# A change to a kernel

A Trainium2 kernel in raw Bass. Each change is traced through the code before it is run; then its result is given, and at the end why.

## The inputs

From the reference program:

~~~python
D_MODEL = 1024
BATCH = 1
SEQ = 512
DEPTH = 2
DEC_BATCH = 8
DEC_SEQ = 4
PAST_LEN = 256
PAGE_SIZE = 128
N_EVEN = (DEPTH + 1) // 2
N_ODD = DEPTH // 2
RET_HEADS = 4
RET_DK = 128
RET_DV = 128
RET_CHUNK = 128
RET_THETA = 10000.0
SG_GROUPS = 4
SG_CH = 128
SG_CHUNK = 128
RET_W = RET_HEADS * RET_DK
SG_W = SG_GROUPS * SG_CH
EVEN_IN = 4 * RET_W + 2 * SG_W
EVEN_OUT = RET_HEADS * RET_DV + SG_W
NSA_HEADS = 16
NSA_KV = 4
HEAD_DIM = D_MODEL // NSA_HEADS
NSA_REP = NSA_HEADS // NSA_KV
NSA_Q_W = NSA_HEADS * HEAD_DIM
NSA_KV_W = 6 * NSA_KV * HEAD_DIM
ODD_IN = NSA_Q_W + NSA_KV_W + 3 * NSA_HEADS
CMP_LEN = 32
CMP_STRIDE = 16
SEL_BLK = 64
SEL_TOPK = 16
SEL_QBLK = 64
WINDOW = 512
WIN_BLK = 128
ROPE_DIM = HEAD_DIM // 4
ROPE_THETA = 500000.0
ATTN_SCALE = HEAD_DIM ** -0.5
D_FF = ((8 * D_MODEL // 3 + 127) // 128) * 128
CONV_W = 3
EPS = 1e-6
NEG = -1e30
FORCE = 1e9
kernel_name = 'retnet_gmlp_nsa_convffn_hybrid_step'
~~~

The reference program's inputs, by name, type and shape:

~~~text
x_prompt: float32 [1, 512, 1024]
x_sample: float32 [8, 4, 1024]
state_ret: float32 [1, 8, 4, 128, 128]
cache_cmp: float32 [1, 20, 128, 2, 4, 64]
cache_sel: float32 [1, 20, 128, 2, 4, 64]
state_win: float32 [1, 8, 256, 2, 4, 64]
state_ffn: float32 [2, 8, 2, 5632]
page_table: int32 [8, 2]
norm_mix_pre: float32 [2, 1024]
norm_mix_post: float32 [2, 1024]
norm_ffn_pre: float32 [2, 1024]
norm_ffn_post: float32 [2, 1024]
e_w_in: float32 [1, 1024, 3072]
e_w_out: float32 [1, 1024, 1024]
e_sg_ln_g: float32 [1, 512]
e_sg_ln_b: float32 [1, 512]
e_sg_w: float32 [1, 4, 128, 128]
e_sg_b: float32 [1, 4, 128]
o_w_in: float32 [1, 1024, 2608]
o_w_out: float32 [1, 1024, 1024]
o_pe_k: float32 [1, 32, 64]
o_pe_v: float32 [1, 32, 64]
o_phi_k: float32 [1, 32, 64, 64]
o_phi_v: float32 [1, 32, 64, 64]
f_w_in: float32 [2, 1024, 5632]
f_conv_w: float32 [2, 3, 5632]
f_conv_b: float32 [2, 5632]
f_w_out: float32 [2, 2816, 1024]
~~~

## The kernel

This version passes the check below. Parts that the changes do not touch are left out, as marked.

~~~python
from contextlib import ExitStack
import numpy as np
import concourse.bass as bass
from concourse import mybir
F32 = mybir.dt.float32
F32R = mybir.dt.float32r
ALU = mybir.AluOpType
ACT = mybir.ActivationFunctionType
AX_X = mybir.AxisListType.X
P = 128
D = 1024
DC = D // P
SEQ, DB, DS = 512, 8, 4
NS = DB * DS
T = NS + SEQ
TH = T // 2
TQ = T // 4
NT = 1 + SEQ // P
RH, DK = 4, 128
FF = 2816
FH = FF // P // 2
G, R, HD = 4, 4, 64
PAST, PAGE = 256, 128
NPG = PAST // PAGE
# ... lines 25 to 103 left out
        for half in range(2):
# ... lines 105 to 117 left out
UNITS = unit_plan()
FIRST_CHUNK = [sum(u[3] for u in UNITS[:n]) for n in range(len(UNITS) + 1)]
E_IN, E_OUT, F0 = 0, 12, 16
FFN_UNITS = 2 * (FH + DC)
O_IN = F0 + FFN_UNITS
O_OUT, O_GATES = O_IN + 11, O_IN + 6
# ... lines 124 to 129 left out
class Order:
    def __init__(self, eng, chain):
        self.eng, self.chain, self.count, self.last = eng, chain, {}, None
    def __call__(self, ins, sem=None):
        sem = self.chain if sem is None else sem
        self.count[id(sem)] = self.count.get(id(sem), 0) + 1
        ins.then_inc(sem, 1)
        self.last = (sem, self.count[id(sem)])
    def wait(self):
        self.eng.wait_ge(*self.last)
def build_program(nc, a, o):
    with ExitStack() as ctx:
        sems = {}
        def sem(name):
            if name not in sems:
                sems[name] = ctx.enter_context(nc.semaphore(name))
            return sems[name]
        place = {"at": 16512}
        def sb(name, shape, dt=F32, at=None):
            size = int(np.prod(shape[1:])) * 4
            size = (size + 31) // 32 * 32
            off = place["at"] if at is None else at
            assert off + size <= nc.sbuf_usable_end, (name, off, size)
            t = nc.alloc_sbuf_tensor_at(name, shape, dt, offset=off)
            if at is None:
                place["at"] = off + size
            return t
        xT = sb("xT", [P, DC, T])
# ... lines 158 to 164 left out
        mean_d, mean_k = sb("mean_d", [P, 32]), sb("mean_k", [P, RH, 32])
        eps, pool_mark = sb("eps", [P, 1]), sb("pool_mark", [1, 1])
        root_probe = sb("root_probe", [P, 1])
        gains = sb("gains", [P, DC, 8])
# ... lines 169 to 171 left out
        rq, rr = sb("rq", [P, TQ]), sb("rr", [P, TQ])
        R0 = place["at"]
        y = sb("y", [P, DC, T])
        aH, aL = sb("aH", [P, FH, T], F32R), sb("aL", [P, FH, T], F32R)
        UW = DB * 6 + 2 + SEQ
        CW = UW - 2
        up = [sb("up0", [P, 2, UW]), sb("up1", [P, 2, UW])]
        conv = sb("conv", [P, 2, CW])
        gated = sb("gated", [P, T])
# ... lines 181 to 184 left out
        rows_out = sb("rows_out", [64, FH * P])
        tail = sb("tail", [P, 2, 64])
# ... lines 187 to 192 stand in the diff
        silu_g, uT = sb("silu_g", [P, RH, T]), sb("uT", [P, RH, T])
        kN, qd = sb("kN", [P, RH, P]), sb("qd", [P, RH, P])
# ... lines 195 to 245 left out
        xsO = sb("xsO", [P, DC, NS], at=R0 + 87808)
# ... lines 247 to 267 left out
        gemm = [ctx.enter_context(nc.psum_tensor(f"gemm{n}", [P, 2, 512], F32)) for n in range(2)]
        misc = ctx.enter_context(nc.psum_tensor("misc", [P, 4, 512], F32))
        b4, b5, b6, b7 = (misc[:, n, :] for n in range(4))
        scratch = nc.dram_tensor("gate_scratch", (NS, 16, 3), F32).ap()
        POOLED = (1, 3, 5)
        def chunk_added(eng, post, m):
            if m in POOLED:
                eng.wait_ge(x_pooled, POOLED_AFTER + len(POOLED) * post + POOLED.index(m) + 1)
            else:
                eng.wait_ge(x_ready, (DC - len(POOLED)) * post + m + 1 - sum(k < m for k in POOLED))
        def token_bank(u, t):
            return gemm[(FIRST_CHUNK[u] + t - 1) % 2][:, (t - 1) // 2, :]
        def halves(ap):
            return ap.rearrange("p (a b) -> p a b", a=2)
# ... lines 282 to 285 left out
        gemm_done = sem("gemm_done")
        evacuated = [sem("evacuated0"), sem("evacuated1")]
        phase = sem("phase")
        h_hi, h_ready, ht_ready = sem("h_hi"), sem("h_ready"), sem("ht_ready")
        sq_ready, sq_used = sem("sq_ready"), sem("sq_used")
        root_ready, rec_ready, rstd_ready = sem("root_ready"), sem("rec_ready"), sem("rstd_ready")
        x_ready, y_scaled = sem("x_ready"), sem("y_scaled")
# ... lines 293 to 296 left out
        x_pooled, POOLED_AFTER = consts, 3
        xt_turned, xt_ready, gain_ready = sem("xt_turned"), sem("xt_ready"), sem("gain_ready")
        part_done, PARTS_AFTER = ident_in, 16
# ... lines 300 to 305 stand in the diff
        cmp_done, cmp_ev, vct_turned = sem("cmp_done"), sem("cmp_ev"), sem("vct_turned")
        e_in = sem("e_in")
        gate_turned, gate_ready, gates_s, gates_sev = sem("gate_turned"), sem("gate_ready"), sem("gates_s"), sem("gates_sev")
        ln_var, ln_root, svn_ready = sem("ln_var"), sem("ln_root"), sem("svn_ready")
        swapped, roped = sem("swapped"), sem("roped")
# ... lines 311 to 318 left out
        ret_ready, mixed, mix_ready = sem("ret_ready"), sem("mixed"), sem("mix_ready")
# ... lines 320 to 323 left out
        tail_set, tail_turned, tail_ev, rows_stored = sem("tail_set"), sem("tail_turned"), sem("tail_ev"), sem("rows_stored")
# ... lines 325 to 348 left out
        RS = misc[:, 1:3, 0:TH]
# ... lines 350 to 352 left out
        def meet(eng, order, n):
            order(eng.drain(), phase)
            if eng is nc.gpsimd:
                eng.wait_ge(phase, N_BAR * (n + 1))
        PAGES_AT = {3: (0,), 4: (1,), 5: (2,), 6: (3, 4), 7: (5, 6)}
# ... lines 358 to 363 stand in the diff
            j, g2 = z // 2, z % 2
            half = slice(64 * g2, 64 * g2 + 64)
            src = gemm[1][half, :, :].rearrange("p a (b j g r n) -> p (a b) j g r n", b=4, j=2, g=2, n=DS)
# ... lines 367 to 412 left out
        landed, total = [], [0, 0]
# ... lines 414 to 428 left out
        def _(sp):
# ... lines 430 to 463 left out
            for u in range(F0):
                if u == E_OUT + 3:
# ... lines 466 to 468 left out
                    for z, phi in enumerate((phiK, phiV)):
                        src = a[("o_phi_k", "o_phi_v")[z]][0].rearrange("(t l) d e -> l d t e", l=2)
# ... lines 471 to 504 left out
        def _(pe):
            order = Order(pe, pe_c)
            def turn(out, in_, sem_=None, k=P, base=0):
# ... lines 508 to 536 left out
            def token_products(u, k, t):
                ts, at = tile_start(t), (k % 4) * 512
                wh, wl = wH[:, u % 2, at:at + 512], wL[:, u % 2, at:at + 512]
                xh, xl = hH[:, k, ts:ts + P], hL[:, k, ts:ts + P]
                for part, (x, w) in enumerate(((xh, wh), (xh, wl), (xl, wh))):
                    ins = pe.matmul(token_bank(u, t), x, w, start=(k == 0 and part == 0), stop=(k == DC - 1 and part == 2))
                return ins
            def turn_in(n):
# ... lines 545 to 554 left out
                for t in range(4):
                    if z < R:
                        src = qN[:, t + 1, (j * R + z) * P:(j * R + z + 1) * P]
                    else:
                        src = kvN[:, t + 1, (2 * (z - 3)) * 256 + j * P:(2 * (z - 3)) * 256 + (j + 1) * P]
# ... lines 560 to 564 left out
            def sample_products(u, xs):
# ... lines 566 to 568 left out
                if parts_before(u) in (0, 1, 4, 5):
                    pe.wait_ge(xs_ready, XS_AFTER + (part + 2 if u >= O_IN else 1))
# ... lines 571 to 574 left out
            def token_unit(u, xs, fill=None):
                part, c0 = token_part(u), FIRST_CHUNK[u]
                ks = range(4 * part, 4 * part + 4)
# ... lines 578 to 583 left out
                if fill is not None:
                    for t in range(3, 5):
                        take_bank(c0 + t - 1, True)
                    for k in ks:
                        pe.wait_ge(h_ready, DC * fill + k + 1)
# ... lines 589 to 597 left out
                            turn_normal(2 * k + 3)
                        if k == 2:
# ... lines 600 to 605 stand in the diff
                    for k in ks:
                        ins = token_products(u, k, t)
# ... lines 608 to 616 left out
            def first_pair(u, fill):
# ... lines 618 to 620 left out
                for k in range(DC):
                    pe.wait_ge(h_ready, DC * fill + k + 1)
                    for j in range(2):
# ... lines 624 to 629 left out
                        if k == DC - 1:
                            order(ins, gemm_done)
# ... lines 632 to 651 stand in the diff
                    ins = pe.matmul(misc[:, 1 + q // 2, (q % 2) * TQ:(q % 2 + 1) * TQ], spread[:, q, :], rr[:, :],
                                    start=True, stop=True)
                order(ins, rstd_ready)
            def stay_busy(count, bank=None):
                for _ in range(count):
                    pe.matmul((b7 if bank is None else bank)[:, 0:P], ident[:, :], ident[:, :], start=True, stop=True)
# ... lines 658 to 677 left out
            def turn_normal(dc):
# ... lines 679 to 682 left out
                elif dc >= 3:
                    pe.wait_ge(h_ready, dc - 2)
# ... lines 685 to 793 left out
            last = FIRST_CHUNK[E_OUT] - 1
# ... lines 795 to 815 left out
            def turn_pages(first):
                if first == DB * NPG - 2:
                    pe.wait_ge(pe_in_land, 32)
                    for z in range(2):
                        turn(b7[:, 16 * z:16 * z + CL // 2], pe_in[:, z, :], pe_turned, k=CL // 2)
                pe.wait_ge(paired, first // 2 + 1)
                for n in (first, first + 1):
                    if n >= 2:
                        pe.wait_ge(page_ev, n - 1)
                    for g in range(G):
                        turn(misc[:, 1 + n % 2, g * P:(g + 1) * P], pairs[:, (n // 2) % 2, n % 2, g, :], page_turned if g == 3 else None)
            def compress(z, l0, l1):
                if z == l0 == 0:
                    pe.wait_ge(page_ev, DB * NPG)
                    pe.wait_ge(pe_ev, 1)
                    pe.wait_ge(phi_in, 16 + PHI_LOADS)
                if z and l0 == 0:
                    last = FIRST_CHUNK[F0] - 1
                    pe.wait_ge(evacuated[1], last // 2 + 1)
                out = gemm[1][:, 0, 0:NBLK] if z else b7[:, 0:NBLK]
                for l in range(l0, l1):
                    for g2 in range(2):
                        ins = pe.matmul(out[64 * g2:64 * g2 + 64, :], (phiK, phiV)[z][:, l, :], cT[:, z, l % 8, g2, :, l // 8:l // 8 + NCS],
                                        start=(l == 0), stop=(l == CL // 2 - 1))
                if l0 < l1 == CL // 2:
                    order(ins, cmp_done)
# ... lines 842 to 846 left out
            def project_out(first, fill, n):
                for i in range(4):
                    unit(first + i)
                    for j in range(2):
# ... lines 851 to 855 left out
                        if 2 * i + j:
                            square_sum(n, 2 * i + j - 1, sqm)
                    if not fill and i == 2:
# ... lines 859 to 871 stand in the diff
                if e:
                    pe.wait_ge(tail_ev, e + 1)
                turn(b7[0:64, 0:P], tail[:, e % 2, :], tail_turned)
            def ffn_product(weight_slot, chunk, j, nk, xh, xl):
                width, (count, odd) = P if nk == FH else 256, chunk
                pe.wait_ge(evacuated[odd], count)
# ... lines 878 to 884 left out
                ins.then_inc(gemm_done, 1)
            def ffn(layer, fill, n):
                first = F0 if layer == 0 else F1
                for half in range(2):
# ... lines 889 to 905 left out
                    with pe.Fori(0, FH // 2) as t:
                        for z in range(2):
                            i = 1 + z
                            pe.wait_ge(lo_ready, t * 2 + (u0 + i + 1))
                            for j in range(2):
                                odd = (c0 + j) % 2
                                if j:
                                    pe.wait_ge(tail_set, t * 2 + (e0 + i))
                                    pe.wait_ge(tail_ev, t * 2 + (e0 + i))
                                ffn_product((u0 + i) % 2, (t * 2 + ((c0 + 2 * i + j) // 2), odd), j, DC, hH, hL)
                            turn(b7[0:64, 0:P], tail[:, (e0 + i - 1) % 2, :]).then_inc(tail_turned, 1)
# ... lines 917 to 925 left out
                    with pe.Fori(0, DC // 2 - 1) as t:
                        for z in range(2):
                            m = 2 + z
# ... lines 929 to 941 stand in the diff
            compress(0, 2, 9)
            for m in range(DC):
                square_sum(2, m, sqm)
                compress(0, min(9 + m, CL // 2), min(10 + m, CL // 2))
            compress(1, 0, 4)
# ... lines 947 to 953 stand in the diff
                pe.wait_ge(sample_ev, SAMPLES_AFTER + 4)
                last = FIRST_CHUNK[O_IN + 2] - 1
                for c in (last - 1, last):
                    pe.wait_ge(evacuated[c % 2], c // 2 + 1)
# ... lines 958 to 968 left out
            for n in range(11):
                u = O_IN + n
                unit(u)
                if u == O_GATES:
                    feature_chunk(u, 0, DC, hH, hL, m=48)
                    c = FIRST_CHUNK[u]
                    pe.wait_ge(evacuated[c % 2], c // 2 + 1)
# ... lines 976 to 990 left out
            def scores(n):
# ... lines 992 to 995 left out
                else:
                    last = FIRST_CHUNK[O_OUT] - 2 + n
                    pe.wait_ge(evacuated[last % 2], last // 2 + 1)
# ... lines 999 to 1140 left out
            stay_busy(2, gemm[0][:, 0, :])
            turn_outputs(DB - 1)
            stay_busy(12, gemm[0][:, 0, :])
# ... lines 1144 to 1150 stand in the diff
                chunk_added(pe, FINAL_POST, m)
                for half in range(2):
# ... lines 1153 to 1163 left out
        def _(act):
            order = Order(act, act_c)
            def activate(out, in_, func, sem_=None, **kw):
                order(act.activation(out, in_, func, **kw), sem_)
            def split_hi(u):
                if u >= LAST_UNIT:
                    return
                act.wait_ge(raw_ready[u % 2], landed[u])
                if u - 2 in TOKEN_UNITS and token_part(u - 2) == 0:
                    act.wait_ge(part_done, PARTS_AFTER + parts_before(u - 2) // 2 + 1)
                elif u >= 2:
# ... lines 1175 to 1188 stand in the diff
                activate(hH[:, k, :], src, ACT.Copy, h_hi)
            def norm_fill(pf, fill):
                for k in range(DC):
                    act.wait_ge(ht_ready, DC * (pf - 1) + k + 1)
                    fill_hi(fill, k, y[:, k, :])
            def chunk_ready(c):
                act.wait_ge(gemm_done, c + 1)
# ... lines 1196 to 1200 left out
            for t in range(NT):
# ... lines 1202 to 1204 left out
                order.wait()
# ... lines 1206 to 1211 left out
            def weight_quarter(k, sem_):
                activate(wH[:, 0, 512 * k:512 * k + 512], raw[:, 0, 512 * k:512 * k + 512], ACT.Copy, sem_)
# ... lines 1214 to 1218 left out
            for k in range(DC):
# ... lines 1220 to 1225 left out
                if k == 2:
                    act.wait_ge(xs_ready, XS_AFTER + 1)
# ... lines 1228 to 1270 left out
            def take_pages(first):
                if first == DB * NPG - 2:
                    act.wait_ge(pe_clear, 2)
                    act.wait_ge(pe_turned, 2)
                    for g2 in range(2):
                        activate(cT[:, :, :, g2, 2 * DB, 0:2], b7[:, 0:32].rearrange("p (z h s) -> p z s h", z=2, h=2), ACT.Copy, pe_ev if g2 else None)
                for n in (first, first + 1):
                    b, z = n // 2, n % 2
                    act.wait_ge(page_turned, n + 1)
                    for g2 in range(2):
                        activate(cT[:, z, :, g2, 0:2 * DB, :].rearrange("p s (j b) u -> p j s b u", j=2)[:, :, :, b, :],
                                 misc[:, 1 + n % 2, :].rearrange("p (j g u s) -> p g j s u", j=2, g=2, s=8)[:, g2], ACT.Copy, page_ev if g2 else None)
            def take_blocks(z):
# ... lines 1284 to 1287 left out
                activate((kcs, vct)[z][:, :, :, :].rearrange("p b j m -> p j b m"),
                         ps[:, 0:2 * DB * NCS].rearrange("p (j b m) -> p j b m", j=2, b=DB), ACT.Identity, cmp_ev,
                         bias=pe_bias[:, z:z + 1])
# ... lines 1291 to 1295 left out
            def project_out(first, n):
                for i in range(4):
# ... lines 1298 to 1301 left out
                    for j in range(2):
                        if first == E_OUT:
                            for b in PAGES_AT.get(2 * i + j, ()):
                                take_pages(2 * b)
# ... lines 1306 to 1318 stand in the diff
                    chunk_added(act, post, m)
                    square(n, m, xT[:, m, :], sq)
                root(n)
            def ffn(layer, n):
                first = F0 if layer == 0 else F1
# ... lines 1324 to 1326 left out
                for half in range(2):
                    for i in range(FH):
                        u, e = first + half * (FH + DC) + i, (2 * layer + half) * FH + i
                        U = up[e % 2]
                        for j in range(2):
                            c = FIRST_CHUNK[u] + j
                            ps = chunk_ready(c)
                            if j == 0 and e >= 2:
                                act.wait_ge(conv_done, 2 * e - 2)
                                act.wait_ge(tail_set, e - 1)
# ... lines 1337 to 1344 left out
                            act.wait_ge(evacuated[c % 2], c // 2 + 1)
# ... lines 1346 to 1357 left out
                        if i == 0:
                            act.wait_ge(gemm_done, FIRST_CHUNK[first + half * (FH + DC)])
                        activate(aH[:, i, :], gated[:, :], ACT.Copy, act_hi)
                    for m in range(DC):
                        u = first + half * (FH + DC) + FH + m
                        split_hi(u + 1)
                        c = FIRST_CHUNK[u]
# ... lines 1365 to 1377 stand in the diff
                    act.wait_ge(rows_stored, 64 * (2 * layer + half))
                activate(rows_out[:, i * P:(i + 1) * P], b7[0:64, 0:P], ACT.Copy, tail_ev)
            project_out(E_OUT, 1)
            next_squares(2, 0, sqm)
# ... lines 1382 to 1388 stand in the diff
                act.wait_ge(cp_turned, z + 1)
                for g2 in range(2):
# ... lines 1391 to 1393 left out
            def take_in(n):
                j, z = TURNS[n]
                act.wait_ge(qk_turned, n + 1)
# ... lines 1397 to 1403 stand in the diff
                    activate(halves(gT[:, :]), chunk_ready(c)[0:48, :, 0:TH], ACT.Sigmoid, evacuated[c % 2])
                    act.wait_ge(g_turned, 1)
                    activate(gN[:, :, :], b5[:, 0:48 * NT].rearrange("p (t e) -> p t e", t=NT), ACT.Copy, g_ready)
# ... lines 1407 to 1501 left out
            for z in range(4):
                dst, src = sample_heads(z)
                activate(dst(hH), src, ACT.Copy, o_hi)
# ... lines 1505 to 1511 stand in the diff
                m, half = n // 2, n % 2
# ... lines 1513 to 1519 left out
        def _(dve):
            order = Order(dve, dve_c)
            def split_lo(u):
                if u >= LAST_UNIT:
                    return
                dve.wait_ge(hi_ready, u + 1)
                order(dve.tensor_tensor(unit_view(wL, u), unit_view(raw, u), unit_view(wH, u).bitcast(F32), ALU.subtract), lo_ready)
            def rec(n):
                dve.wait_ge(root_ready, n)
                if n > 1:
                    dve.wait_ge(rstd_ready, n - 1)
                order(dve.reciprocal(rr[:, :], rq[:, :]), rec_ready)
                dve.wait_ge(rstd_ready, n)
            def fill_lo(fill, k, src, first=0):
                dve.wait_ge(h_hi, DC * fill + (k - first) % DC + 1)
                order(dve.tensor_tensor(hL[:, k, :], src, hH[:, k, :].bitcast(F32), ALU.subtract), h_ready)
            def norm_fill(n, fill, xs=None):
                rec(n)
                for k in range(DC + 1):
                    if k < DC:
                        order(dve.scalar_tensor_tensor(halves(y[:, k, :]), halves(xT[:, k, :]), gains[:, k, NORM_GAIN[n]:NORM_GAIN[n] + 1],
                                                       RS, ALU.mult, ALU.mult), ht_ready)
                    if k:
# ... lines 1543 to 1548 stand in the diff
                    if k < DC:
                        order(dve.scalar_tensor_tensor(halves(y[:, k, :]), halves(y[:, k, :]), gains[:, k, NORM_GAIN[n]:NORM_GAIN[n] + 1],
                                                       RS, ALU.mult, ALU.mult), y_scaled)
                    if k and k - 1 not in POOLED:
                        dve.wait_ge(y_scaled, DC * (n // 2) + k)
                        order(dve.tensor_tensor(xT[:, k - 1, :], xT[:, k - 1, :], y[:, k - 1, :], ALU.add), x_ready)
                order.wait()
                dve.wait_ge(x_pooled, POOLED_AFTER + len(POOLED) * (n // 2 + 1))
            def scale_tile(t):
# ... lines 1558 to 1560 left out
                order.wait()
# ... lines 1562 to 1628 left out
            def rope(c, what, j):
                rc = 2 * what + j
                dst, h = (qT, rc) if what < 2 else (kT, rc - 4)
                scale = 1.0 if what < 2 else DK ** -0.5
# ... lines 1633 to 1695 left out
            for n in range(12):
# ... lines 1697 to 1707 left out
                for j in range(UNITS[u][3]):
                    c = FIRST_CHUNK[u] + j
                    if n == 1:
                        dve.wait_ge(gemm_done, c + 1)
# ... lines 1712 to 1716 left out
                    elif what in (8, 9):
                        m = 2 * (what - 8) + j
                        dve.wait_ge(gemm_done, c + 1)
# ... lines 1720 to 1738 left out
            last = FIRST_CHUNK[E_OUT] - 1
            dve.wait_ge(evacuated[last % 2], last // 2 + 1)
# ... lines 1741 to 1748 left out
            for h in range(RH + 1):
# ... lines 1750 to 1752 left out
                if h:
                    fill_lo(1, h - 1, qT[:, h - 1, :], 4)
            meet(dve, order, 1)
# ... lines 1756 to 1761 stand in the diff
                            order(dve.memset(cT[:, z, :, :, 2 * DB, :], 0.0), pe_clear)
                    if first == E_OUT:
# ... lines 1764 to 1773 left out
            def ffn(layer):
                first = F0 if layer == 0 else F1
                for half in range(2):
                    for i in range(FH):
                        u, e = first + half * (FH + DC) + i, (2 * layer + half) * FH + i
                        U = up[e % 2]
                        for j in range(2):
# ... lines 1781 to 1783 left out
                            order.wait()
# ... lines 1785 to 1796 left out
                        order(dve.tensor_tensor(aL[:, i, :], gated[:, :], aH[:, i, :].bitcast(F32), ALU.subtract), act_ready)
                    for m in range(DC):
                        u = first + half * (FH + DC) + FH + m
# ... lines 1800 to 1813 stand in the diff
                dve.wait_ge(qk_turned, n + 1)
                order(dve.tensor_copy(qTs[j][:, z, :] if z < R else (ksT, kwT)[z - R][:, j, :], misc[:, 2 + n % 2 if n < 6 else 3, :]), qk_ev[1])
            def turn_tiles(t0, t1):
                for t in range(max(t0, 1), t1):
                    c = FIRST_CHUNK[O_OUT] - 5 + t
                    dve.wait_ge(evacuated[c % 2], c // 2 + 1)
# ... lines 1820 to 1824 left out
                order.wait()
                for dst, p1, p2 in ((ta, x1, cos), (tb, x2, sin), (tc, x2, cos), (td, x1, sin)):
                    order(dve.tensor_tensor(dst, p1, p2, ALU.mult))
                order.wait()
                order(dve.tensor_tensor(x1, ta, tb, ALU.subtract))
                order(dve.tensor_tensor(x2, tc, td, ALU.add), o_ropes)
            def take_sample_queries():
                dve.wait_ge(qs_turned, 1)
                order.wait()
# ... lines 1834 to 1839 left out
            for n in range(11):
                u = O_IN + n
                in_second = u in TOKEN_UNITS and token_part(u) == 1
                columns = UNITS[u][2][0] if in_second else None
                if in_second and columns < D:
# ... lines 1845 to 1851 stand in the diff
                    order(dve.memset(qN[:, 0, :], 0.0))
                    order.wait()
# ... lines 1854 to 1865 left out
                order.wait()
                for last in (FIRST_CHUNK[u + 1] - 2, FIRST_CHUNK[u + 1] - 1):
                    dve.wait_ge(evacuated[last % 2], last // 2 + 1)
                for g in ((0, 1) if columns < D else (0,)):
# ... lines 1870 to 1880 left out
                    order.wait()
                    order(dve.tensor_tensor(x1, ta, tb, ALU.subtract))
                    order(dve.tensor_tensor(x2, tc, td, ALU.add), o_ropes)
                    order.wait()
            meet(dve, order, 3)
            def mask(n):
# ... lines 1887 to 1890 left out
                if w == 0:
# ... lines 1892 to 1894 left out
                    order.wait()
# ... lines 1896 to 1957 left out
            order.wait()
# ... lines 1959 to 1961 left out
            order.wait()
            order(dve.reciprocal(rsc[:, :, 2], rss[:, :, 2]))
            order.wait()
            dve.wait_ge(gs_in, GS_LOADS)
            order(dve.tensor_tensor(rsc[:, :, 2], rsc[:, :, 2], gS[:, :, 0], ALU.mult))
            order.wait()
            order(dve.tensor_tensor(css[:, :, :], css[:, :, :], rsc[:, :, 2].unsqueeze(2).to_broadcast([P, DB, NCS]), ALU.mult))
            order.wait()
# ... lines 1970 to 1975 left out
            for b in range(DB):
# ... lines 1977 to 1986 left out
                for br in range(2):
# ... lines 1988 to 1990 left out
                    order.wait()
                    order(dve.tensor_scalar(prs[:, b % 2, br, :], prs[:, b % 2, br, :], rsc[:, b, br:br + 1], gS[:, b, br + 1:br + 2], ALU.mult, ALU.mult), s_scaled)
            take_outputs(DB - 1)
            for z in range(4):
                dve.wait_ge(o_hi, 8 + 4)
                dst, src = sample_heads(z)
# ... lines 1997 to 2004 stand in the diff
        @block.gpsimd
        def _(pool):
# ... lines 2007 to 2009 left out
            order.wait()
            order(pool.memset(mean_k[:, :, :].rearrange("p h m -> p (h m)")[:, 0:33 * (RH - 1) + 1:33], 1.0 / DK), consts)
            order(pool.memset(eps[:, :], EPS), consts)
            for dst, src in ((spread[:, :, :], a["spread"].rearrange("p (q m) -> p q m", q=4)),
                             (gin[0:2, :], a["norm_mix_pre"]), (gin[2:4, :], a["norm_mix_post"]),
                             (gin[4:6, :], a["norm_ffn_pre"]), (gin[6:8, :], a["norm_ffn_post"])):
                pool.dma_start(dst, src).then_inc(loads, 16)
            order(pool.memset(pool_mark[:, :], 0.0), phase)
            pool.wait_ge(raw_ready[0], landed[0])
            for dst, src in ((decay[:, :, :], by4(a["decay"])), (decs[:, :, :], by4(a["decay_s"])),
# ... lines 2020 to 2025 left out
                pool.dma_start(dst, src).then_inc(e_in, 16)
# ... lines 2027 to 2030 left out
            pool.wait_ge(svn_ready, 1)
# ... lines 2032 to 2050 left out
            def residual(post):
                for k in POOLED:
                    pool.wait_ge(y_scaled, DC * post + k + 1)
                    order(pool.tensor_tensor(xT[:, k, :], xT[:, k, :], y[:, k, :], ALU.add), x_pooled)
# ... lines 2055 to 2060 left out
            def ffn(layer):
# ... lines 2062 to 2077 left out
                first = F0 if layer == 0 else F1
# ... lines 2079 to 2108 left out
            for phi, name in ((phiK2, "o_phi_k"), (phiV2, "o_phi_v")):
                src = a[name][0].rearrange("(t l) d e -> l d t e", l=2)
# ... lines 2111 to 2113 left out
            def store_rows(br, sem_):
                name = ("cmp_rows", "sel_rows", "win")[br]
                last = FIRST_CHUNK[O_IN + 2 * br + 2] - 1
# ... lines 2117 to 2215 left out
~~~

## The check

Each version is built for the chip and then run in the instruction-level simulator with its race detector on. The run must end, and the outputs must be finite and agree with the reference within bounds. A version can fail by a data race, a semaphore race, a deadlock, NaN or inf, wrong values, a read of memory that it has not written, or a refusal by the build. The simulator fills memory that was never written with NaN and refuses most reads of bytes that still belong to an earlier tile.

## Change 1, to the kernel above

~~~diff
--- before.py
+++ after.py
@@ -187,6 +187,21 @@
         sqf = [conv[:, 0, 0:T], conv[:, 1, 0:T]]
         sqm_t = sb("sqm", [P, 2, T], at=R0 + DC * T * 4)
         sqm = [sqm_t[:, 0, :], sqm_t[:, 1, :]]
+        sums_t = sb("sums_t", [P, 5, T], at=R0 + (DC + 2) * T * 4)
+        class Expanded:
+            def __init__(self, post, turn, bufs):
+                self.post, self.turn = post, turn
+                self.tmp, self.acc_x, self.acc_gy, self.acc_xy, self.xy = bufs
+            def squared(self, m, of_y):
+                return SQUARES_AFTER + 17 * self.turn + 2 * m + (2 if of_y else 1)
+            def added(self, m, of_y):
+                return ADDED_AFTER + 14 * self.turn + 2 * m - (0 if of_y else 1)
+            def last_xy(self):
+                return ADDED_AFTER + 14 * self.turn + 14
+            def spread_kept(self):
+                return SQUARES_AFTER + 17 * self.turn + 17
+        EXPANDED = {3: Expanded(3, 0, (up[0][:, 0, 0:T], up[0][:, 1, 0:T], up[1][:, 0, 0:T], up[1][:, 1, 0:T], gated[:, :])),
+                    5: Expanded(5, 1, tuple(sums_t[:, z, :] for z in range(5)))}
         place["at"] = R0
         qT, kT = sb("qT", [P, RH, T]), sb("kT", [P, RH, T])
         vN, svn = sb("vN", [P, NT, 512]), sb("svn", [P, NT, 512])
@@ -300,6 +315,10 @@
         sample_read, READS_AFTER = xt_turned, 7 + DC
         xs_ready, XS_AFTER = gain_ready, 1
         sample_ev, SAMPLES_AFTER = xt_ready, 2
+        squared, SQUARES_AFTER = sem("swapped"), 2 * RH
+        added, ADDED_AFTER = sem("mix_ready"), NT
+        total_ready, TOTALS_AFTER = sem("svn_ready"), 1
+        summed, SUMS_AFTER = sem("mixed"), NT
         phi_in, page_in = sem("phi_in"), [sem(f"page_in{n}") for n in range(2)]
         page_turned, page_ev, pe_in_land = sem("page_turned"), sem("page_ev"), sem("pe_in_land")
         pe_clear, paired, pe_turned, pe_ev, bias_ev = sem("pe_clear"), sem("paired"), sem("pe_turned"), sem("pe_ev"), sem("bias_ev")
@@ -358,6 +377,9 @@
         PAIRED_AT = ((), (0, 1), (2, 3, 4), (5, 6, 7))
         FILL_AFTER = [0, E_OUT, F0, O_IN, F1]
         NORM_GAIN = [0, 2, 4, 6, 1, 3, 5, 7]
+        SQUARED_NORMS = [1, 2, 3, 5, 7]
+        def squares_before(n):
+            return DC * SQUARED_NORMS.index(n)
         def queries_of(t, j):
             return qN[:, t, j * 512:j * 512 + 512].rearrange("p (r g d) -> p g r d", r=R, g=2)
         def sample_heads(z):
@@ -600,6 +622,14 @@
                             sample_products(u, xs)
                     order(ins, part_done)
                     return
+                if u == O_IN + 1:
+                    for k in ks:
+                        pe.wait_ge(h_ready, DC * 3 + k + 1)
+                        for t in range(1, NT):
+                            ins = token_products(u, k, t)
+                            if k == DC - 1:
+                                order(ins, gemm_done)
+                    return
                 for t in range(1, NT):
                     if part == 0 and t >= 3:
                         take_bank(c0 + t - 1, True)
@@ -632,20 +662,37 @@
             def unit(u):
                 pe.wait_ge(lo_ready, u + 1)
             def square_sum(n, m, sq):
-                pe.wait_ge(sq_ready, DC * (n - 1) + m + 1)
+                pe.wait_ge(sq_ready, squares_before(n) + m + 1)
                 if m == 0 and n > 1:
                     pe.wait_ge(root_ready, n - 1)
                 for q in range(4):
                     ins = pe.matmul(b4[32 * q:32 * q + 32, 0:TQ], mean_d[:, :], sq[m % 2][:, q * TQ:(q + 1) * TQ],
                                     start=(m == 0), stop=(m == DC - 1))
                 order(ins, sq_used)
-            def next_norm(n, sq):
-                stay_busy(12)
-                for m in range(DC):
-                    square_sum(n, m, sq)
-                    stay_busy(1 if m < DC - 1 else 6)
+            def sum_into(at, src, start, stop):
+                for q in range(4):
+                    ins = pe.matmul(b7[32 * q:32 * q + 32, at * TQ:(at + 1) * TQ], mean_d[:, :], src[:, q * TQ:(q + 1) * TQ], start=start, stop=stop)
+                return ins
+            def expanded_norms(n, last, sq):
+                ex, other = EXPANDED[n], (last - 1) % 2
+                idle = gemm[other][:, 0, :]
+                pe.wait_ge(evacuated[other], (last - 1) // 2 + 1)
+                pe.wait_ge(added, ex.added(DC - 1, False))
+                sum_into(0, ex.acc_x, True, True)
+                sum_into(1, ex.acc_xy, True, False)
+                stay_busy(3, idle)
+                square_sum(n, DC - 1, sq)
+                pe.wait_ge(added, ex.last_xy())
+                sum_into(1, ex.xy, False, True)
+                sum_into(2, ex.acc_gy, True, False)
+                pe.wait_ge(squared, ex.squared(DC - 1, True))
+                order(sum_into(2, ex.tmp, False, True), summed)
+                stay_busy(4, idle)
                 spread_rstd(n)
-                stay_busy(10)
+                stay_busy(10, idle)
+                pe.wait_ge(squared, ex.spread_kept())
+                spread_rstd(n + 1)
+                stay_busy(10, idle)
             def spread_rstd(n):
                 pe.wait_ge(rec_ready, n)
                 for q in range(4):
@@ -859,13 +906,12 @@
                         rows_in_turned(1)
                 if not fill:
                     pe.wait_ge(rows_ev, 6)
-                if fill:
-                    turn_pages(DB * NPG - 2)
+                if not fill:
+                    expanded_norms(n, FIRST_CHUNK[first + 4] - 1, sqm)
+                    return
+                turn_pages(DB * NPG - 2)
                 square_sum(n, DC - 1, sqm)
-                if fill:
-                    compress(0, 0, 2)
-                else:
-                    stay_busy(6)
+                compress(0, 0, 2)
                 spread_rstd(n)
             def tail_turn(e):
                 pe.wait_ge(tail_set, e + 1)
@@ -929,13 +975,16 @@
                             pe.wait_ge(lo_ready, t * 2 + (u1 + m + 1))
                             ffn_product((u1 + m) % 2, (t + (c1 + m) // 2, (c1 + m) % 2), 0, FH, aH, aL)
                             if half:
-                                pe.wait_ge(sq_ready, t * 2 + (DC * (n - 1) + m))
+                                pe.wait_ge(sq_ready, t * 2 + (squares_before(n) + m))
                                 for q in range(4):
                                     ins = pe.matmul(b4[32 * q:32 * q + 32, 0:TQ], mean_d[:, :],
                                                     sqf[(m - 1) % 2][:, q * TQ:(q + 1) * TQ], start=False, stop=False)
                                 ins.then_inc(sq_used, 1)
+                pe.wait_ge(tail_ev, 4 * FH + 1 if layer else 2 * FH + 1)
+                if layer == 0:
+                    expanded_norms(n, FIRST_CHUNK[O_IN] - 1, sqf)
+                    return
                 square_sum(n, DC - 1, sqf)
-                pe.wait_ge(tail_ev, 4 * FH + 1 if layer else 2 * FH + 1)
                 stay_busy(6)
                 spread_rstd(n)
             project_out(E_OUT, 1, 1)
@@ -947,7 +996,6 @@
             spread_rstd(2)
             compress(1, 4, CL // 2)
             ffn(0, 2, 3)
-            next_norm(4, sqf)
             meet(pe, order, 2)
             def turn_rows():
                 pe.wait_ge(o_ropes, 1)
@@ -1144,7 +1192,6 @@
             meet(pe, order, 5)
             pe.wait_ge(o_lo, 8 + 4)
             project_out(O_OUT, None, 5)
-            next_norm(6, sqm)
             ffn(1, 4, 7)
             stay_busy(16, gemm[0][:, 0, :])
             for m in range(DC):
@@ -1175,14 +1222,31 @@
                     act.wait_ge(gemm_done, FIRST_CHUNK[u - 1])
                 activate(unit_view(wH, u), unit_view(raw, u), ACT.Copy, hi_ready)
             def square(n, m, src, sq):
-                if DC * (n - 1) + m >= 2:
-                    act.wait_ge(sq_used, DC * (n - 1) + m - 1)
+                if squares_before(n) + m >= 2:
+                    act.wait_ge(sq_used, squares_before(n) + m - 1)
                 activate(sq[m % 2], src, ACT.Square, sq_ready)
             def root(n):
-                act.wait_ge(sq_used, DC * n)
+                act.wait_ge(sq_used, squares_before(n) + DC)
                 if n > 1:
                     act.wait_ge(rec_ready, n - 1)
                 activate(rq[:, :], b4[:, 0:TQ], ACT.Sqrt, root_ready, bias=eps[:, 0:1])
+            def square_x(n, m):
+                ex = EXPANDED[n]
+                if m >= 2:
+                    act.wait_ge(added, ex.added(m - 1, True))
+                activate(ex.tmp if m else ex.acc_x, xT[:, m, :], ACT.Square, squared)
+            def square_gy(n, m):
+                ex, g = EXPANDED[n], NORM_GAIN[n]
+                if m:
+                    act.wait_ge(added, ex.added(m, False))
+                activate(ex.tmp if m else ex.acc_gy, y[:, m, :], ACT.Square, squared, scale=gains[:, m, g:g + 1])
+            def expanded_roots(n):
+                ex = EXPANDED[n]
+                root(n)
+                act.wait_ge(rstd_ready, n)
+                act.wait_ge(total_ready, TOTALS_AFTER + ex.turn + 1)
+                activate(rq[:, :], ex.xy[:, 0:TQ], ACT.Sqrt, root_ready, bias=eps[:, 0:1])
+                activate(halves(ex.acc_x), RS, ACT.Copy, squared)
             def fill_hi(fill, k, src, first=0):
                 if k == first and fill:
                     act.wait_ge(gemm_done, FIRST_CHUNK[FILL_AFTER[fill]])
@@ -1306,13 +1370,19 @@
                             if j == 0:
                                 split_hi(first + i + 1)
                         c, m = FIRST_CHUNK[first + i] + j, 2 * i + j
+                        if first == O_OUT:
+                            square_x(n, m)
                         activate(halves(y[:, m, :]), chunk_ready(c)[:, :, 0:TH], ACT.Copy, evacuated[c % 2])
                         act.wait_ge(evacuated[c % 2], c // 2 + 1)
                         square(n, m, y[:, m, :], sqm)
+                        if first == O_OUT:
+                            square_gy(n, m)
                     if first == O_OUT and i == 2:
                         take_rows(1)
-                if first == E_OUT:
-                    take_pages(DB * NPG - 2)
+                if first == O_OUT:
+                    expanded_roots(n)
+                    return
+                take_pages(DB * NPG - 2)
                 root(n)
             def next_squares(n, post, sq):
                 for m in range(DC):
@@ -1365,13 +1435,22 @@
                         if half == 0:
                             activate(halves(y[:, m, :]), chunk_ready(c)[:, :, 0:TH], ACT.Copy, evacuated[c % 2])
                         else:
+                            if layer == 0 and m:
+                                square_x(n, m)
                             act.wait_ge(evacuated[c % 2], c // 2 + 1)
                             square(n, m, y[:, m, :], sqf)
                         if m == 0:
                             tail_out(e, FH - 1, half, layer)
                             if half:
                                 load_root()
-                root(n)
+                                if layer == 0:
+                                    square_x(n, 0)
+                        if half and layer == 0:
+                            square_gy(n, m)
+                if layer == 0:
+                    expanded_roots(n)
+                else:
+                    root(n)
             def tail_out(e, i, half, layer):
                 act.wait_ge(tail_turned, e + 1)
                 if i == 0 and (half or layer):
@@ -1382,7 +1461,7 @@
             take_blocks(0)
             norm_fill(1, 2)
             ffn(0, 3)
-            next_squares(4, 1, sqf)
+            split_hi(O_IN + 1)
             norm_fill(2, 3)
             meet(act, order, 2)
             def take_rows_turned(z):
@@ -1397,7 +1476,7 @@
                 activate(qTs[j][:, z, :] if z < R else (ksT, kwT)[z - R][:, j, :], misc[:, 2 + n % 2 if n < 6 else 3, :], ACT.Copy, qk_ev[0])
             for n in range(11):
                 u = O_IN + n
-                if n < 10:
+                if 0 < n < 10:
                     split_hi(u + 1)
                 if u == O_GATES:
                     c = FIRST_CHUNK[u]
@@ -1505,7 +1584,6 @@
             meet(act, order, 5)
             project_out(O_OUT, 5)
             split_hi(F1 + 1)
-            next_squares(6, 2, sqm)
             norm_fill(3, 4)
             ffn(1, 7)
             for n in range(2 * DC):
@@ -1543,6 +1621,65 @@
                         fill_lo(fill, k - 1, y[:, k - 1, :])
                     if xs is not None and k in (4, 8):
                         order(dve.tensor_copy(xs[:, k - 4:k, :], y[:, k - 4:k, 0:NS]), xs_ready)
+            def add_x(n, m):
+                ex = EXPANDED[n]
+                dve.wait_ge(squared, ex.squared(m, False))
+                order.wait()
+                order(dve.tensor_tensor(ex.acc_x, ex.acc_x, ex.tmp, ALU.add), added)
+            def add_xy(n, m):
+                ex, g = EXPANDED[n], NORM_GAIN[n]
+                order.wait()
+                order(dve.scalar_tensor_tensor(ex.xy if m else ex.acc_xy, y[:, m, :], gains[:, m, g:g + 1], xT[:, m, :], ALU.mult, ALU.mult),
+                      added if m == DC - 1 else None)
+                if 0 < m < DC - 1:
+                    order.wait()
+                    order(dve.tensor_tensor(ex.acc_xy, ex.acc_xy, ex.xy, ALU.add))
+            def add_gy(n, m):
+                ex = EXPANDED[n]
+                dve.wait_ge(squared, ex.squared(m, True))
+                order.wait()
+                order(dve.tensor_tensor(ex.acc_gy, ex.acc_gy, ex.tmp, ALU.add), added)
+            def expanded_norms(n, fill, xs=None, next_split=None):
+                ex, total = EXPANDED[n], EXPANDED[n].xy[:, 0:TQ]
+                dve.wait_ge(root_ready, n)
+                order(dve.reciprocal(rr[:, :], rq[:, :]), rec_ready)
+                dve.wait_ge(summed, SUMS_AFTER + ex.turn + 1)
+                order.wait()
+                order(dve.tensor_tensor(total, b7[:, 2 * TQ:3 * TQ], rr[:, :], ALU.mult))
+                order.wait()
+                order(dve.scalar_tensor_tensor(total, b7[:, TQ:2 * TQ], 2.0, total, ALU.mult, ALU.add))
+                order.wait()
+                order(dve.tensor_tensor(total, total, rr[:, :], ALU.mult))
+                order.wait()
+                order(dve.tensor_tensor(total, total, b7[:, 0:TQ], ALU.add))
+                order.wait()
+                order(dve.tensor_scalar(total, total, 0.0, None, ALU.max), total_ready)
+                dve.wait_ge(rstd_ready, n)
+                dve.wait_ge(root_ready, n + 1)
+                order(dve.reciprocal(rr[:, :], rq[:, :]), rec_ready)
+                dve.wait_ge(squared, ex.spread_kept())
+                for k in range(DC + 3):
+                    if k < DC:
+                        order(dve.scalar_tensor_tensor(y[:, k, :], y[:, k, :], gains[:, k, NORM_GAIN[n]:NORM_GAIN[n] + 1],
+                                                       ex.acc_x, ALU.mult, ALU.mult), y_scaled)
+                    if k == 4 and next_split is not None:
+                        split_lo(next_split)
+                    if 1 <= k <= DC and k - 1 not in POOLED:
+                        dve.wait_ge(y_scaled, DC * (n // 2) + k)
+                        order(dve.tensor_tensor(xT[:, k - 1, :], xT[:, k - 1, :], y[:, k - 1, :], ALU.add), x_ready)
+                    if k == 2:
+                        dve.wait_ge(rstd_ready, n + 1)
+                    if 2 <= k < DC + 2:
+                        if k - 2 in POOLED:
+                            dve.wait_ge(x_pooled, POOLED_AFTER + len(POOLED) * (n // 2) + POOLED.index(k - 2) + 1)
+                        else:
+                            dve.wait_ge(x_ready, (DC - len(POOLED)) * (n // 2) + k - 1 - sum(m < k - 2 for m in POOLED))
+                        order(dve.scalar_tensor_tensor(halves(y[:, k - 2, :]), halves(xT[:, k - 2, :]), gains[:, k - 2, NORM_GAIN[n + 1]:NORM_GAIN[n + 1] + 1],
+                                                       RS, ALU.mult, ALU.mult), ht_ready)
+                    if k >= 3:
+                        fill_lo(fill, k - 3, y[:, k - 3, :])
+                    if xs is not None and k - 2 in (4, 8):
+                        order(dve.tensor_copy(xs[:, k - 6:k - 2, :], y[:, k - 6:k - 2, 0:NS]), xs_ready)
             def residual(n):
                 rec(n)
                 for k in range(DC + 1):
@@ -1756,6 +1893,15 @@
             def project_out(first):
                 for i in range(4):
                     split_lo(first + i + 1)
+                    if first == O_OUT:
+                        for m in (2 * i, 2 * i + 1):
+                            c = FIRST_CHUNK[first] + m
+                            if m:
+                                add_x(5, m)
+                            dve.wait_ge(evacuated[c % 2], c // 2 + 1)
+                            add_xy(5, m)
+                            if 0 < m < DC - 1:
+                                add_gy(5, m)
                     if first == E_OUT and i == 0:
                         dve.wait_ge(phase, 2 * N_BAR)
                         for z in range(2):
@@ -1800,14 +1946,21 @@
                         split_lo(u + 1)
                         if half:
                             c = FIRST_CHUNK[u]
+                            if layer == 0 and m:
+                                add_x(3, m)
                             dve.wait_ge(gemm_done, c + 1)
                             order(dve.tensor_tensor(halves(y[:, m, :]), halves(y[:, m, :]), gemm[c % 2][:, :, 0:TH], ALU.add), evacuated[c % 2])
+                            if layer == 0:
+                                if m == 0:
+                                    dve.wait_ge(tail_set, e + 1)
+                                add_xy(3, m)
+                                if 0 < m < DC - 1:
+                                    add_gy(3, m)
             project_out(E_OUT)
             residual(1)
             norm_fill(2, 2)
             ffn(0)
-            residual(3)
-            norm_fill(4, 3, xsO)
+            expanded_norms(3, 3, xsO, O_IN + 1)
             meet(dve, order, 2)
             def take_in(n):
                 j, z = TURNS[n]
@@ -1845,7 +1998,7 @@
                     sample_rows(u, queries_of(0, columns // 512)[0:NS], lambda ps: ps.rearrange("p (g r d) -> p g r d", g=2, r=R))
                 elif in_second:
                     sample_rows(u, kvN[0:NS, 0, columns - D:columns - D + 512])
-                if n < 10:
+                if 0 < n < 10:
                     split_lo(u + 1)
                 if n == 0:
                     order(dve.memset(kvN[:, 0, :], 0.0))
@@ -1997,8 +2150,7 @@
                 order(dve.tensor_tensor(dst(hL), src, dst(hH).bitcast(F32), ALU.subtract), o_lo)
             meet(dve, order, 5)
             project_out(O_OUT)
-            residual(5)
-            norm_fill(6, 4)
+            expanded_norms(5, 4)
             split_lo(F1 + 1)
             ffn(1)
             residual(7)
~~~

### Trace

1. Hunks in order.
- `sums_t` is placed at R0+21760 (5×2176 B). `Expanded` supplies counts and five buffers per turn: turn 0 uses `up0`, `up1`, `gated`; turn 1 uses `sums_t`.
- Four semaphores are renamed: `squared`=swapped (base 8), `added`=mix_ready (base 5), `total_ready`=svn_ready (base 1), `summed`=mixed (base 5).
- `SQUARED_NORMS` re-bases `sq_ready`/`sq_used`.
- PE: a new branch for unit O_IN+1; `sum_into` in b7; `expanded_norms` replaces `next_norm`, in O_OUT's `project_out` and in ffn layer 0.
- ACT: `square_x`, `square_gy`, `expanded_roots`; `next_squares(4..)` and `next_squares(6..)` are removed; `split_hi(O_IN+1)` moves earlier.
- DVE: `add_x`, `add_xy`, `add_gy`, `expanded_norms`; `residual(3)`/`norm_fill(4)` and `residual(5)`/`norm_fill(6)` are replaced; `split_lo(O_IN+1)` moves into the loop.

2. Space and overlap. T=544, so one row is 2176 B. `sums_t` ends at R0+32640 and overlays `aH` (R0+17408 to R0+41344). It is written only in O_OUT, after `meet(act, order, 5)`, before ffn(1) writes `aH`. `sqm` already lies just below it. The odd layer's own layout is left out. The `up` slices hold 562 columns, and 544 are used.

3. Do the `squared` counts agree? In ffn layer 0, m=0 runs `square`, `tail_out`, `square_x(n, 0)`, `square_gy(n, 0)`, giving 1 and 2. m=1 gives 3 and 4; m=7 gives 15 and 16; the final Copy of RS is 17. `squared(m, of_y)` returns 2m+1 or 2m+2, and `spread_kept` returns 17. They agree. Base 8 depends on left-out lines.

4. `added`: m=1 gives add_x 1 and add_gy 2. m=4 gives 7 and 8. m=7 gives add_x 13, then add_xy 14. The formulas 2m−1, 2m and 14 match. Can the waits form a cycle? `square_gy(7)` needs 13, from add_x(7), which needs `squared` 15, from square_x(7), which needs added(6, True)=12. add_gy(6) supplies that after square_gy(6). No cycle appears.

5. `sq_ready` and `sq_used`: `squares_before` is 0, 8, 16, 24, 32 for norms 1, 2, 3, 5, 7. ACT waits `squares_before(n) + m - 1` and PE `squares_before(n) + m + 1`; both use the same base, and norms 4 and 6 lost both their squares and their sums. `root_ready`, `rec_ready` and `rstd_ready` still advance for every n, since n+1 is produced by the second root, reciprocal and spread.

6. b7 accumulation. TQ=136, so columns 0 to 407 fit one bank. Group 1 opens with start=True, then continues with start=False; between them only b4 and the idle gemm bank are written. Group 2 opens after group 1 ends, so the bank-wide bit clear that the Trainium skill's PSUM page describes harms no open group. DVE reads b7 after `summed`. Each DVE instruction takes a single PSUM tensor: `b7[:, TQ:2 * TQ], 2.0, total` pairs it with SBUF. That is legal.

7. Turn-0 buffers. The last up unit is e=21, which uses `up1`. ACT writes `up0` and `up1` after `tail_out`, which waits `tail_turned` 22 and hence `tail_set` 22. DVE waits `tail_set, e + 1` before writing `acc_xy`. `gated` is first overwritten at m=1 by DVE, after its own aL subtraction, which follows ACT's Copy. The Pool lines behind `tail_set` are left out.

8. DVE neighbours in ffn layer 0, half 1. The lines are:
`order(dve.tensor_tensor(halves(y[:, m, :]), halves(y[:, m, :]), gemm[c % 2][:, :, 0:TH], ALU.add), evacuated[c % 2])`
followed by `add_xy(3, m)`, which starts with `order.wait()` and reads `y[:, m, :]`. Does that wait cover the write?
`Order.__call__` keeps `self.count[id(sem)]` per Order object, so it counts only DVE's increments. `wait` does `self.eng.wait_ge(*self.last)`. But `evacuated` is also incremented by ACT: `activate(halves(y[:, m, :]), ..., evacuated[c % 2])` for 8 chunks of E_OUT's project_out and for 8 chunks of layer 0's half 0.

9. With numbers: the convention `evacuated[c % 2], c // 2 + 1` makes the semaphore's total c//2+1 after chunk c. ACT has supplied at least 4 of each parity in E_OUT and 4 in half 0. DVE's own count at chunk c is therefore at most c//2+1−8, while the semaphore already stands at c//2 before this add finishes. The `order.wait()` is met at once.

10. Does another wait cover it? At m=0, `dve.wait_ge(tail_set, e + 1)` concerns tail work, not `y[:, 0, :]`. At m=1, the preceding `add_x` runs before the add. At m=7 nothing stands between either. `dve.wait_ge(gemm_done, c + 1)` precedes the write. ACT does wait `evacuated[c % 2], c // 2 + 1` before squaring y, but DVE does not wait for ACT until `add_gy`, after the read. The O_OUT path differs: there DVE issues `dve.wait_ge(evacuated[c % 2], c // 2 + 1)` before `add_xy(5, m)`, so it is covered.

11. Is queue order enough? The Trainium skill's VectorE page says the drain between two VectorE ops does not make a same-engine read-after-write safe, and that the reader can see the tail stale. So the read of `y[:, m, :]` in `scalar_tensor_tensor` is unordered with its write, for all eight m.

12. Remaining places. In DVE `expanded_norms`, xT and y dependences have explicit `x_ready`, `x_pooled`, `y_scaled` counts, and `fill_lo` waits `h_hi`. The scaled `y[:, k-2, :]` is rewritten only after the residual add that read it. For a Pool-owned k, `x_pooled` covers it. `fill_hi`'s wait on `ht_ready` keeps its old count, since ht_ready still gets DC per pre-norm. PE's O_IN+1 branch has no bank wait printed; the lines above it are left out. Whether `added` shares the per-engine count weakness depends on who increments mix_ready earlier, which is also left out.

13. Weighing: counts, PSUM groups and buffers close on the printed lines. The one open item is `add_xy` in layer 0, whose chain wait compares DVE's private count with a semaphore ACT also raises. It is present on every schedule and met at m=0 of layer 0's second half, before any value could reach an output. The forecast is a data race on `y`, reported by the race detector.

Verdict before the run: it fails with a data race (chance of passing: 14 in 100).

### Result

The version failed with a data race.

~~~text
RaceCondition: Single-core race (core 0)
READ(y_68) without proper synchronization with prior op WRITE(y_68) which is DVE instruction #412, but this READ is only synchronized with DVE instructions through #410.
Prior Instruction I-12047 : DVE TensorTensor wait:S[gemm_done]>=85 out=[dt.float32@y_68_set:[[4352, 128], [1, 544]]] in=[dt.float32@y_68_set:[[4352, 128], [1, 544]], dt.float32@gemm0_set:[[1024, 128], [512, 2], [1, 272]]] op=AluOpType.add  update:S[evacuated0]++1
Current Instruction I-12050 : DVE TensorScalarPtr wait:S[evacuated0]>=9 out=[dt.float32@up1_72_set+562:[[1124, 128], [1, 544]]] in=[dt.float32@y_68_set:[[4352, 128], [1, 544]], dt.float32@gains_62_set+6:[[64, 128], [1, 1]], dt.float32@xT_49_set:[[4352, 128], [1, 544]]] op0=AluOpType.mult reverse0=False op1=AluOpType.mult reverse1=False apply_transpose=False is_tensor_scalar_addr=False is_scalar_tensor_tensor=True is_tensor_tensor_scan=False negate_second_output=False  update:S[dve_chain]++1
~~~

## Trying a fix

Steps 8 to 11 found it: #412 is the add into `y`, I-12050 is `add_xy(3, 0)`, and its `evacuated0` wait for 9 is DVE's private count. For chunk 84 (`gemm_done` 85) the wait needs the shared total, `c // 2 + 1` = 43, as O_OUT's path has.

~~~diff
--- before.py
+++ after.py
@@ -1954,4 +1954,5 @@
                                 if m == 0:
                                     dve.wait_ge(tail_set, e + 1)
+                                dve.wait_ge(evacuated[c % 2], c // 2 + 1)
                                 add_xy(3, m)
                                 if 0 < m < DC - 1:
~~~

The wait counts the add's own increment, for all eight m, with the same total that ACT already awaits before squaring `y`; it therefore needs no later event and adds no cycle. O_OUT's `add_xy` has such a wait already, and the chain wait inside `add_xy` also covers the accumulators. The remaining risk is a fault that the first race hid: the reused semaphores' bases, the O_IN + 1 branch's banks or the `sums_t` overlay, all resting partly on left-out lines. Chance of passing: 72 in 100.

The patched version passed the check.

The run confirms that the added wait removes the race and that no second fault stops the check; the patched version was not run on a chip. The patch cures the fault. It takes back no part of the change. The printed lines show no other place to mend. The remaining risks that the forecast names rested partly on left-out lines.

## Why change 1 failed

The wait before the read did not prove that DVE's own write was done: ACT's increments had already met DVE's private count. The Trainium skill's VectorE page shows that queue order alone does not make such a read safe; a wait that lies behind the write, directly or through another engine, does. That page measured scalar operands and a copy of a tile's tail; this read covers a whole row, so harm on a chip is unclear. Before the change, DVE first read the finished `y` after `rec(n)`, behind ACT's `evacuated` wait, square, sums and root.

The trace in hindsight. The forecast was right, and steps 8 to 11 decided it.

Step 12 is false in "`fill_hi`'s wait on `ht_ready`": that wait stands in ACT's `norm_fill`, while `fill_hi` prints a wait on `gemm_done`.

Step 11's "for all eight m" follows from the code; the message shows only m=0. Step 10's "until `add_gy`" holds only for m=1 to 6: at m=0 and m=7 `add_gy` does not run, and DVE's next wait for ACT comes after that pass of the loop, which is still after the read.

Step 13's "before any value could reach an output" goes beyond the printed lines: ACT's wait for `rows_stored` 64 in layer 0's second half shows that rows were stored earlier, and where they go is left out.

Step 3's base 8, step 7's Pool side and step 12's doubts on `added` and on the O_IN + 1 branch's banks rested on left-out lines. The patched version keeps them and passed the check, which settles them for the simulator.

To carry over. When a change makes an engine read its own fresh output through a "wait for my last increment" helper, check whether another engine can raise that semaphore before the write ends. If so, the private count does not prove the write done. Wait for a total that cannot be reached without the write, give the write a semaphore of its own, or rely on another wait that lies behind the write.
